# A change to a kernel

A Trainium2 kernel in Tile for eight cores. Each change is traced through the code before it is run; then its result is given, and at the end why.

## The inputs

From the reference program:

~~~python
D_MODEL = 1024
BATCH = 1
SEQ = 512
DEPTH = 2
N_A_LAYERS = DEPTH // 2
N_B_LAYERS = DEPTH - N_A_LAYERS
HEAD_DIM = 64
N_FOX_HEADS = 12
FOX_WIDTH = N_FOX_HEADS * HEAD_DIM
N_DIFF_HEADS = 6
DIFF_QK_WIDTH = N_DIFF_HEADS * 2 * HEAD_DIM
DIFF_V_WIDTH = N_DIFF_HEADS * 2 * HEAD_DIM
N_MEM = 256
N_MEM_HEADS = 4
MEM_WIDTH = N_MEM_HEADS * HEAD_DIM
MIX_WIDTH = FOX_WIDTH + MEM_WIDTH
A_IN_WIDTH = 3 * FOX_WIDTH + N_FOX_HEADS + MEM_WIDTH
B_IN_WIDTH = DIFF_QK_WIDTH + MEM_WIDTH
SHARED_KV_WIDTH = DIFF_QK_WIDTH + DIFF_V_WIDTH
D_FF = -(-8 * D_MODEL // (3 * 256)) * 256
BLOCK_Q = 128
ROPE_THETA = 10000.0
NORM_EPS = 1e-6
kernel_name = "yoco_fox_diffattn_hybrid"
_drawn_inputs = setup_float32
def setup_float32(seed: int = 0) -> dict:
    key = jax.random.key(0)
    ks = jax.random.split(key, 20)
    def nrm(k, shape, fan_in):
        return jax.random.normal(k, shape, jnp.float32) * (fan_in ** -0.5)
    def gain(k, shape):
        return 1.0 + 0.02 * jax.random.normal(k, shape, jnp.float32)
    return {
        "x": jax.random.normal(ks[0], (BATCH, SEQ, D_MODEL), jnp.float32),
        "mem": jax.random.normal(ks[1], (BATCH, N_MEM, D_MODEL), jnp.float32),
        "attn_norm_g": gain(ks[2], (DEPTH, D_MODEL)),
        "mem_norm_g": gain(ks[3], (DEPTH, D_MODEL)),
        "w_mem_kv": nrm(ks[4], (DEPTH, D_MODEL, 2 * MEM_WIDTH), D_MODEL),
        "w_out": nrm(ks[5], (DEPTH, MIX_WIDTH, D_MODEL), MIX_WIDTH),
        "ffn_norm_g": gain(ks[6], (DEPTH, D_MODEL)),
        "w_gate_up": nrm(ks[7], (DEPTH, D_MODEL, 2 * D_FF), D_MODEL),
        "w_down": nrm(ks[8], (DEPTH, D_FF, D_MODEL), D_FF),
        "a_w_in": nrm(ks[9], (N_A_LAYERS, D_MODEL, A_IN_WIDTH), D_MODEL),
        "a_b_f": jax.random.uniform(ks[10], (N_A_LAYERS, N_FOX_HEADS), jnp.float32, 1.0, 4.0),
        "b_w_in": nrm(ks[11], (N_B_LAYERS, D_MODEL, B_IN_WIDTH), D_MODEL),
        "b_lambda_q1": 0.1 * jax.random.normal(ks[12], (N_B_LAYERS, HEAD_DIM), jnp.float32),
        "b_lambda_k1": 0.1 * jax.random.normal(ks[13], (N_B_LAYERS, HEAD_DIM), jnp.float32),
        "b_lambda_q2": 0.1 * jax.random.normal(ks[14], (N_B_LAYERS, HEAD_DIM), jnp.float32),
        "b_lambda_k2": 0.1 * jax.random.normal(ks[15], (N_B_LAYERS, HEAD_DIM), jnp.float32),
        "b_subln_g": gain(ks[16], (N_B_LAYERS, 2 * HEAD_DIM)),
        "kv_norm_g": gain(ks[17], (D_MODEL,)),
        "w_kv_shared": nrm(ks[18], (D_MODEL, SHARED_KV_WIDTH), D_MODEL),
        "final_norm_g": gain(ks[19], (D_MODEL,)),
    }
def setup_float32(seed=0):
    import zlib
    import numpy as np
    out = dict(_drawn_inputs(seed))
    spreads = {}
    factors = {'attn_norm_g': 3.397,
     'mem_norm_g': 8.0,
     'b_lambda_q2': 200.0,
     'b_subln_g': 100.36,
     'kv_norm_g': 4.323,
     'final_norm_g': 22.816,
     'ffn_norm_g': 3.648,
     'b_lambda_q1': 2.736}
    for name, (base, spread) in spreads.items():
        noise = np.random.default_rng([zlib.crc32(name.encode()), seed]).standard_normal(out[name].shape)
        drawn = base * np.exp(spread * noise) if base else spread * noise
        out[name] = jnp.asarray(drawn.astype(out[name].dtype))
    for name, factor in factors.items():
        out[name] = (out[name] * factor).astype(out[name].dtype)
    return out
def setup_inputs():
    return {k: jnp.asarray(v).astype(jnp.bfloat16) for k, v in setup_float32(0).items()}
~~~

## The kernel

This version passes the check below.

~~~python
import math
import numpy as np
import ml_dtypes
from concourse import mybir
import concourse.bass as bass
BF = mybir.dt.bfloat16
HF = mybir.dt.float16
F32 = mybir.dt.float32
ALU = mybir.AluOpType
ACT = mybir.ActivationFunctionType
AX = mybir.AxisListType
ds = bass.ds
EPS = 1e-6
G8 = [list(range(8))]
LAMBDA_INIT = 0.8 - 0.6 * math.exp(-0.3)
NEG = -1e30
def input_shard_spec():
    return {"x": (None, ("core_a", "core_b", "hbm"), None)}
def _consts():
    bf = ml_dtypes.bfloat16
    ident = np.eye(128, dtype=np.float32)
    perm = np.zeros((128, 128), np.float32)
    for i in range(128):
        perm[i ^ 32, i] = 1.0
    q = np.arange(128)
    tri = np.where(q[:, None] >= q[None, :], 0.0, NEG).astype(np.float32)
    uo = np.where(q[:, None] <= q[None, :], 1.0, 0.0).astype(np.float32)
    cb = np.concatenate([ident, perm, tri, uo], axis=1).astype(bf)
    msk = np.zeros((2, 128, 256), np.float32)
    for e in range(2):
        rows = 64 * (q // 32) + 32 * e + (q % 32)
        msk[e] = np.where(rows[:, None] >= np.arange(256)[None, :], 0.0, NEG)
    sel = np.zeros((8, 76, 256), np.float32)
    for c in range(8):
        p, e = c // 2, c % 2
        for o in (0, 64):
            sel[c, o + 3 * p + 2 * e, :128] = 1.0
            sel[c, o + 3 * p + 1, 128:] = 1.0
    inv = np.power(10000.0, -np.arange(32, dtype=np.float64) * (2.0 / 64))
    ang = np.arange(512, dtype=np.float64)[None, :] * inv[np.arange(128) % 32][:, None]
    sgn = np.where((np.arange(128) % 64) < 32, -1.0, 1.0)[:, None]
    rope = np.concatenate([np.cos(ang), np.sin(ang) * -sgn], axis=1).astype(np.float32)
    return cb, msk.astype(bf), sel.astype(bf), rope
def kernel(tc, ins, outs):
    nc = tc.nc
    V, S, T, P = nc.vector, nc.scalar, nc.tensor, nc.gpsimd
    out = outs[0]
    cb_d, msk_d, sel_d, rope_d = [
        nc.inline_tensor(a, name=n) for a, n in zip(_consts(), ("cst_cb", "cst_msk", "cst_sel", "cst_rope"))
    ]
    pid = nc.partition_id()
    e_ = pid % 2
    p_ = pid // 2
    own = p_ * 3 + e_ * 2
    sh = p_ * 3 + 1
    ET = mybir.EngineType
    from contextlib import ExitStack
    with ExitStack() as st:
        cp = st.enter_context(tc.sbuf_pool(name="cp", bufs=1))
        wk = st.enter_context(tc.sbuf_pool(name="wk", bufs=2))
        pp = st.enter_context(tc.psum_pool(name="pp", bufs=8))
        st.enter_context(tc.manual_schedule(engines={ET.PE, ET.SP, ET.Activation, ET.DVE, ET.Pool}))
        def ps(shape=(128, 512), dt=F32):
            return pp.tile(list(shape), dt, name="ps", tag="ps")
        def sb(shape, dt, name, **kw):
            return cp.tile(list(shape), dt, name=name, **kw)
        def load(dst, src, eng=None):
            return (eng or nc.sync).dma_start(out=dst, in_=src)
        def wcols(dst, w, off, n):
            return load(dst, w[:, ds(off, n)].rearrange("(k p) c -> p k c", p=128))
        def gate(dma, inst):
            tc.add_manual_dep(dma.ins, inst.ins.name, mybir.DependencyInfo(mybir.DependencyClass.Sync, mybir.DependencyReason.DATA),
                              reason="loads leave the DMA queues to the exchanges")
        x = ins["x"][0]
        wa = ins["a_w_in"][0]
        xo = sb([64, 1024], BF, "xo")
        load(xo[:], x[:, :])
        cb = sb([128, 512], BF, "cb")
        load(cb[:, 0:128], cb_d[:, 0:128])
        gr0 = sb([8, 128], BF, "gr0")
        load(gr0[:], ins["attn_norm_g"][0].rearrange("(a b) -> a b", b=128))
        S.preload_act_table_set("natural_log_exp_and_others")
        bfb = sb([128, 12], BF, "bfb")
        load(bfb[:], ins["a_b_f"][0:1, :].to_broadcast([128, 12]), nc.scalar)
        ident, perm, tri, upper = cb[:, 0:128], cb[:, 128:256], cb[:, 256:384], cb[:, 384:512]
        WV = sb([128, 8, 140], BF, "WVa")
        WK = sb([128, 8, 128], BF, "WKa")
        WQ = sb([128, 8, 128], BF, "WQa")
        load(WV[:, :, 128:140], wa[:, 2304:2316].rearrange("(k p) c -> p k c", p=128))
        mn = sb([128, 2, 1024], BF, "mn")
        load(mn[:], ins["mem"][0].rearrange("(t p) c -> p t c", p=128))
        wcols(WK[:, :, 0:64], wa, own * 64 + 768, 64)
        wcols(WK[:, :, 64:128], wa, sh * 64 + 768, 64)
        epst = sb([128, 1], F32, "epst")
        V.memset(epst[:], EPS)
        wz = sb([128, 512], BF, "wz")
        V.memset(wz[:], 0.0)
        ones = sb([128, 128], BF, "ones")
        V.memset(ones[:], 1.0 / 1024)
        one512 = sb([128, 384], BF, "one512")
        P.memset(one512[:], 1.0)
        ones32 = sb([128, 64], F32, "ones32")
        P.memset(ones32[:], 1.0)
        one1 = sb([1, 1], F32, "one1")
        P.memset(one1[:], 1.0)
        crow = sb([76, 512], HF, "crow")
        P.memset(crow[:], 0.0)
        id16 = sb([128, 128], HF, "id16")
        P.tensor_copy(id16[:], ident)
        def warm(n, cols=512):
            o = ps()
            for _ in range(n):
                T.matmul(o[:, 0:cols], wz[:, 0:128], wz[:, 0:cols], start=True, stop=True)
        def rstd_of(dst, ms):
            S.activation(dst, ms, ACT.Ln, bias=epst[0:dst.shape[0], :])
            return S.activation(dst, dst, ACT.Exp, scale=-0.5)
        AL = "R p S f -> S p R f"
        XT = [sb([128, 4, 2, 8, 64], HF, "XT0", tag="X0")]
        hT = sb([128, 2, 4, 8, 64], HF, "hT", tag="X1")
        RB = [sb([128, 8, 64], F32, f"RB{i}") for i in range(4)]
        RSt = [sb([128, 4, 8, 2, 64], HF, "RS0", tag="RS")]
        warm(3)
        ssx = sb([64, 2], F32, "ssx")
        jk = [wk.tile([64, 512], BF, name=f"jk{i}", tag="b512", bufs=6) for i in range(2)]
        S.activation(jk[0][:], xo[:, 0:512], ACT.Square, scale=1.0 / 32, accum_out=ssx[:, 0:1])
        V.scalar_tensor_tensor(jk[1][:], xo[:, 512:1024], 1.0 / 1024, xo[:, 512:1024], ALU.mult, ALU.mult, accum_out=ssx[:, 1:2])
        g0p = ps((128, 8), BF)
        T.transpose(g0p[:], gr0[:], ident[0:8, 0:8])
        warm(4)
        g0 = sb([128, 8], F32, "g0")
        rx = sb([64, 1], F32, "rx")
        V.tensor_tensor(rx[:], ssx[:, 0:1], ssx[:, 1:2], ALU.add)
        rstd_of(rx[:], rx[:])
        V.tensor_copy(g0[:], g0p[:])
        xh = sb([64, 1024], HF, "xh")
        V.tensor_scalar(xh[:], xo[:], rx[:], None, ALU.mult)
        pt = ps((128, 8, 64), HF)
        for k in range(8):
            T.transpose(pt[:, k, :], xh[:, k * 128:(k + 1) * 128], id16[0:64, 0:64])
        hs = sb([128, 2, 4, 64], HF, "hs")
        with tc.collective(replica_groups=G8, shared_outs=[hT[:]], sems=2) as cc:
            for h in range(2):
                hsi = V.tensor_tensor(hs[:, h], pt[:, 4 * h:4 * h + 4, :], g0[:, 4 * h:4 * h + 4].unsqueeze(2).to_broadcast([128, 4, 64]), ALU.mult)
                i0 = cc.remote_dma_broadcast_einops(hT[:, h], hs[:, h], remote_sem=cc.sems[h], repeat="R p k f -> S p k R f")
                cc.wait_inc(cc.sems[h], i0, acquire=[hT[:, h]])
        gate(wcols(WQ[:, :, 0:64], wa, own * 64, 64), hsi)
        wcols(WQ[:, :, 64:128], wa, sh * 64, 64)
        load(cb[:, 128:512], cb_d[:, 128:512])
        gr = sb([64, 128], BF, "gr")
        GI = dict(a0=0, a1=8, m0=16, m1=24, f0=32, f1=40, kv=48, fin=56)
        for i, n in enumerate(("attn_norm_g", "mem_norm_g", "ffn_norm_g")):
            load(gr[16 * i:16 * i + 16, :], ins[n][:, :].rearrange("l (a b) -> (l a) b", b=128))
        for i, n in enumerate(("kv_norm_g", "final_norm_g")):
            load(gr[48 + 8 * i:56 + 8 * i, :], ins[n][:].rearrange("(a b) -> a b", b=128))
        sel = sb([76, 256], BF, "sel")
        load(sel[:], sel_d[ds(pid, 1), :, :].rearrange("a p c -> p (a c)"))
        msk = sb([128, 256], BF, "msk")
        load(msk[:], msk_d[ds(e_, 1), :, :].rearrange("a p c -> p (a c)"))
        wcols(WV[:, :, 0:64], wa, own * 64 + 1536, 64)
        wcols(WV[:, :, 64:128], wa, sh * 64 + 1536, 64)
        WMK = [sb([128, 8, 128], BF, f"wmk{l}") for l in range(2)]
        WM = sb([128, 8, 64], BF, "WMa")
        def load_wmk(l):
            wcols(WMK[l][:, :, 0:64], ins["w_mem_kv"][l], p_ * 64, 64)
            wcols(WMK[l][:, :, 64:128], ins["w_mem_kv"][l], p_ * 64 + 256, 64)
        load_wmk(0)
        wcols(WM[:], wa, p_ * 64 + 2316, 64)
        load_wmk(1)
        WOa = sb([128, 8, 1024], BF, "WOa", tag="WO")
        wo = ins["w_out"][0]
        wo12 = wo[0:768, :].rearrange("(p m d) c -> m d p c", m=3, d=64)
        for h in range(2):
            load(WOa[0:64, 4 * h:4 * h + 4:2, :], wo12[0, :, 2 * h:2 * h + 2, :])
            load(WOa[0:64, 4 * h + 1:4 * h + 4:2, :], wo12[2, :, 2 * h:2 * h + 2, :])
            load(WOa[64:128, 2 * h:2 * h + 2, :], wo12[1, :, 2 * h:2 * h + 2, :])
            load(WOa[64:128, 4 + 2 * h:6 + 2 * h, :], wo[768 + 128 * h:896 + 128 * h, :].rearrange("(t p) c -> p t c", p=64))
        MJ = (128, 128, 96)
        GU = [sb([128, 8, 704], BF, f"GU{l}") for l in range(2)]
        WD = [sb([128, 3, 1024], BF, f"WD{l}") for l in range(2)]
        def load_gu(l, ks=(0, 4)):
            w = ins["w_gate_up"][l]
            return [load(GU[l][:, k:k + 4, 352 * h:352 * h + 352],
                         w[128 * k:128 * k + 512, ds(pid * 352 + 2816 * h, 352)].rearrange("(k p) c -> p k c", p=128))
                    for k in ks for h in range(2)]
        def load_wd(l):
            w = ins["w_down"][l]
            load(WD[l][:, 0:2, :], w[ds(pid * 352, 256), :].rearrange("(j p) c -> p j c", p=128))
            load(WD[l][0:96, 2, :], w[ds(pid * 352 + 256, 96), :])
        load_gu(0)
        wb, wkv = ins["b_w_in"][0], ins["w_kv_shared"]
        WKb = sb([128, 8, 128], BF, "WKb")
        WQb = sb([128, 8, 128], BF, "WQb")
        WMb = sb([128, 8, 64], BF, "WMb")
        WVb = sb([128, 8, 256], BF, "WVb")
        CR = sb([128, 512], F32, "CR")
        SR = sb([128, 512], F32, "SR")
        def load_b():
            first = wcols(WVb[:, :, 0:128], wkv, (own // 2) * 128 + 768, 128)
            wcols(WVb[:, :, 128:256], wkv, (sh // 2) * 128 + 768, 128)
            wcols(WKb[:, :, 0:64], wkv, own * 64, 64)
            wcols(WKb[:, :, 64:128], wkv, sh * 64, 64)
            wcols(WQb[:, :, 0:64], wb, own * 64, 64)
            wcols(WQb[:, :, 64:128], wb, sh * 64, 64)
            wcols(WMb[:], wb, p_ * 64 + 768, 64)
            return first
        sg = sb([128, 1], BF, "sg")
        lam4 = sb([128, 4, 64], BF, "lam4")
        def load_small():
            load(CR[:], rope_d[:, 0:512])
            load(SR[:], rope_d[:, 512:1024])
            load(sg[:], ins["b_subln_g"][0].rearrange("(a b) -> a b", b=1))
            for i, n in enumerate(("b_lambda_q1", "b_lambda_k1", "b_lambda_q2", "b_lambda_k2")):
                load(lam4[:, i, :], ins[n][0:1, :].to_broadcast([128, 64]))
        WOb = None
        def load_wob():
            wo1 = ins["w_out"][1]
            first = None
            for h in range(6):
                d = load(WOb[:, h, :], wo1[128 * h:128 * h + 128, :])
                first = first or d
            for h in range(2):
                load(WOb[64 * h:64 * h + 64, 6:8, :], wo1[768 + 128 * h:896 + 128 * h, :].rearrange("(t p) c -> p t c", p=64))
            return first
        def bcast_rows(rs, n):
            o = ps((n, 128 * len(rs)))
            for t, r in enumerate(rs):
                d = wk.tile([128, 128], F32, name="d32", bufs=2)
                V.tensor_scalar(d[:], ident, r[:], None, ALU.mult)
                T.matmul(o[:, 128 * t:128 * t + 128], ones32[:, 0:n], d[:], start=True, stop=True)
            return o
        MT = sb([128, 8, 256], BF, "MT")
        rm = []
        def tr8(src, idn, dt):
            pt = ps((128, 8, 128), dt)
            for k in range(8):
                T.transpose(pt[:, k, :], src[:, k * 128:(k + 1) * 128], idn)
            return pt
        def pre_mem_t(t):
            pt = tr8(mn[:, t, :], ident, BF)
            d = MT[:, :, 128 * t:128 * t + 128]
            junk = wk.tile([128, 1024], BF, name="junk", bufs=2)
            ss = wk.tile([128, 1], F32, name="ss", bufs=2)
            r_ = sb([128, 1], F32, f"rm{t}")
            if t:
                S.copy(d, pt[:])
                V.scalar_tensor_tensor(junk[:], mn[:, t, :], 1.0 / 1024, mn[:, t, :], ALU.mult, ALU.mult, accum_out=ss[:])
            else:
                V.tensor_copy(d, pt[:])
                S.activation(junk[:], mn[:, t, :], ACT.Square, scale=1.0 / 32, accum_out=ss[:])
            rstd_of(r_[:], ss[:])
            rm.append(r_)
        warm(1)
        pre_mem_t(0)
        pre_mem_t(1)
        warm(4)
        def hk(k):
            return hT[:, k // 4, k % 4]
        kps, fps = ps((128, 8, 64)), ps((128, 4, 12))
        for h in range(2):
            for t in range(4):
                for k in range(4 * h, 4 * h + 4):
                    T.matmul(fps[:, t, :], hk(k)[:, 2 * t:2 * t + 2, :], WV[:, k, 128:140],
                             start=(k == 0 and t == 0), stop=(k == 7), skip_group_check=True)
            for k in range(4 * h, 4 * h + 4):
                T.matmul(kps[:], WK[:, k, :], hk(k), start=(k == 0), stop=(k == 7))
        zf = sb([128, 4, 12], F32, "zf")
        V.tensor_tensor(zf[:], fps[:], bfb[:].unsqueeze(1).to_broadcast([128, 4, 12]), ALU.add)
        az = sb([128, 48], F32, "az")
        zff = zf[:].rearrange("p a b -> p (a b)")
        S.activation(az[:], zff, ACT.Abs)
        S.activation(az[:], az[:], ACT.Exp, scale=-1.0)
        S.activation(az[:], az[:], ACT.Ln, bias=1.0)
        zm = sb([128, 48], F32, "zm")
        V.tensor_scalar(zm[:], zff, -1.0, 0.0, ALU.mult, ALU.max)
        KTa = sb([128, 512], HF, "KTa")
        S.copy(KTa[:], kps[:].rearrange("p a b -> p (a b)"))
        nlf = sb([128, 48], F32, "nlf")
        V.tensor_tensor(nlf[:], zm[:], az[:], ALU.add)
        nlh = sb([128, 4, 12], HF, "nlh")
        nhf = nlh[:].rearrange("p a b -> p (a b)")
        V.tensor_copy(nhf, nlf[:])
        nll = sb([128, 4, 12], HF, "nll")
        V.tensor_tensor(nll[:].rearrange("p a b -> p (a b)"), nlf[:], nhf, ALU.subtract)
        ncs = ps((12, 512))
        for b in range(4):
            for i, w in enumerate((nlh, nll)):
                T.matmul(ncs[:, 128 * b:128 * b + 128], w[:, b, :], upper, start=(b == 0 and i == 0), stop=(b == 3 and i == 1), skip_group_check=True)
                if b < 3:
                    T.matmul(ncs[:, 128 * b + 128:512], w[:, b, :], one512[:, 0:384 - 128 * b], start=False, stop=False, skip_group_check=True)
        def proj(w, n, rhs_of, N=512, shape=None):
            o = ps((n, N) if shape is None else shape)
            for k in range(8):
                T.matmul(o[:], w[:, k, 0:n], rhs_of(k), start=(k == 0), stop=(k == 7))
            return o
        qps = proj(WQ, 128, hk, shape=(128, 8, 64))
        S.copy(crow[0:12, :], ncs[:])
        V.tensor_tensor(crow[64:76, :], ncs[:], crow[0:12, :], ALU.subtract)
        QOa = sb([64, 512], HF, "QOa")
        V.tensor_scalar(QOa[:], qps[0:64].rearrange("p a b -> p (a b)"), 0.125, None, ALU.mult)
        QSa = sb([128, 8, 32], HF, "QSa")
        V.tensor_scalar(QSa[64:128], qps[64:128, :, ds(e_ * 32, 32)], 0.125, None, ALU.mult)
        Va = sb([128, 4, 128], HF, "Va")
        def v_tile(t):
            v = ps((128, 128))
            for k in range(8):
                T.matmul(v[:], hk(k)[:, 2 * t:2 * t + 2, :], WV[:, k, 0:128], start=(k == 0), stop=(k == 7))
            (S.copy if t % 2 else V.tensor_copy)(Va[:, t, :], v[:])
        def sub32(ap):
            return ap.rearrange("p (b s) -> p b s", s=64)[:, :, ds(e_ * 32, 32)]
        class Tile_:
            pass
        def mk_tile(q, kT, nk, biases, vof, dv, part0, evac):
            a = Tile_()
            a.q, a.kT, a.nk, a.biases, a.vof, a.dv, a.p0, a.evac = q, kT, nk, biases, vof, dv, part0, evac
            return a
        def st_scores(a):
            nk = a.nk
            a.s = s = ps()
            T.matmul(s[:, 0:nk], a.q, a.kT, start=True, stop=not a.biases)
            for i, (l, r, c0) in enumerate(a.biases):
                T.matmul(s[:, c0:nk], l, r, start=False, stop=(i == len(a.biases) - 1))
        def st_max(a):
            nk, s = a.nk, a.s
            a.nm = wk.tile([128, 1], F32, name="nm", bufs=6)
            V.tensor_reduce(a.nm[:], s[:, 0:nk], AX.X, ALU.max, negate=True)
            a.pr = wk.tile([128, 512], HF, name="pr", bufs=4)
            a.rs = wk.tile([128, 1], F32, name="rsum", bufs=6)
            S.activation(a.pr[:, 0:nk], s[:, 0:nk], ACT.Exp, bias=a.nm[:], accum_out=a.rs[:])
        def st_diag(a):
            V.reciprocal(a.rs[:], a.rs[:])
            a.dg = wk.tile([128, 128], HF, name="dg", bufs=4)
            V.tensor_scalar(a.dg[:], id16[:], a.rs[:], None, ALU.mult)
        def st_transpose(a, i):
            nk = a.nk
            pt = ps()
            for b in range(nk // 128):
                T.matmul(pt[:, 128 * b:128 * b + 128], a.pr[:, 128 * b:128 * b + 128], a.dg[:], start=True, stop=True)
            a.pT = wk.tile([128, 512], HF, name="pT", bufs=3)
            S.copy(a.pT[:, 0:nk], pt[:, 0:nk])
        def st_av(a, i):
            nb = a.nk // 128
            y = ps((128, 128))
            yv = y[a.p0:a.p0 + a.dv, :]
            for b in range(nb):
                T.matmul(yv, a.vof(b), a.pT[:, 128 * b:128 * b + 128], start=(b == 0), stop=(b == nb - 1))
            a.done = a.evac(yv, S if i % 2 else V)
        def attention(tiles, depth=1):
            n = len(tiles)
            def scores(i):
                if i < n:
                    st_scores(tiles[i])
            for i in range(depth):
                scores(i)
            for i in range(n + 4):
                if i < n:
                    if tiles[i].pre:
                        tiles[i].pre()
                    scores(i + depth)
                    st_max(tiles[i])
                if 0 <= i - 1 < n:
                    st_diag(tiles[i - 1])
                if 0 <= i - 2 < n:
                    st_transpose(tiles[i - 2], i)
                if 0 <= i - 3 < n:
                    st_av(tiles[i - 3], i)
        Tile_.pre = None
        def cpy(eng, dst, src):
            if eng is S:
                return S.copy(dst, src)
            return V.tensor_copy(dst, src)
        YO = sb([64, 8, 64], HF, "YO")
        YS = sb([128, 8, 2, 32], HF, "YS")
        def evac_sh(dst):
            return lambda y, eng: cpy(eng, dst, y.rearrange("p (b i) -> p b i", i=32))
        def evac_own(Y, t):
            return lambda y, eng: cpy(eng, Y[:, 2 * t:2 * t + 2, :], y.rearrange("p (s f) -> p s f", f=64))
        MQh = sb([64, 256], HF, "MQh")
        MQl = sb([64, 256], HF, "MQl")
        mkh = [sb([64, 256], HF, f"mk{l}") for l in range(2)]
        mkl0 = sb([64, 256], HF, "mkl0")
        mv = [sb([128, 2, 64], HF, f"mv{l}") for l in range(2)]
        gall = sb([128, 64], F32, "gall")
        gq = sb([128, 8], F32, "gq")
        Rm = sb([64, 256], F32, "Rm")
        wkh = sb([128, 8, 64], HF, "wkh")
        wkl = sb([128, 8, 64], HF, "wkl")
        def pre_gains():
            gps = ps((128, 64), BF)
            T.transpose(gps[:], gr[:], ident[0:64, 0:64])
            V.tensor_copy(gall[:], gps[:])
            V.tensor_scalar(gq[:], gall[:, 8:16], 0.125, None, ALU.mult)
        def gain_b(o, n):
            return gall[:, o:o + 8].unsqueeze(2).to_broadcast([128, 8, n])
        def pre_mq():
            mps = proj(WM, 64, lambda k: hk(k)[:, :, ds(e_ * 32, 32)], shape=(64, 8, 32))
            mf = mps[:].rearrange("p a b -> p (a b)")
            S.activation(MQh[:], mf, ACT.Copy, scale=0.125)
            V.scalar_tensor_tensor(MQl[:], mf, 0.125, MQh[:], ALU.mult, ALU.subtract)
        def pre_wk():
            w32 = sb([128, 8, 64], F32, "wk32")
            P.tensor_tensor(w32[:], WMK[0][:, :, 0:64], gain_b(GI["m0"], 64), ALU.mult)
            P.tensor_copy(wkh[:], w32[:])
            P.tensor_tensor(wkl[:], w32[:], wkh[:], ALU.subtract)
            fold(WMK[0], "m0", P, slice(64, 128))
            fold(WMK[1], "m1", P)
        def fold(w, g, eng=P, cols=slice(None)):
            g_ = gq if g == "q" else gall
            o = 0 if g == "q" else GI[g]
            h = w[:].bitcast(HF)
            n = w[:, 0, cols].shape[1]
            eng.tensor_tensor(h[:, :, cols], w[:, :, cols], g_[:, o:o + 8].unsqueeze(2).to_broadcast([128, 8, n]), ALU.mult)
            return h
        def memk_mm(l, kp, ws, ks):
            for k in ks:
                for i, w in enumerate(ws):
                    T.matmul(kp[:], w[:, k, 0:64], MT[:, k, :], start=(k + i == 0), stop=(k == 7 and i == len(ws) - 1))
        def memk_end(l, kp):
            wh = WMK[l][:].bitcast(HF)
            if l == 0:
                k32 = sb([64, 256], F32, "mk32")
                V.tensor_tensor(k32[:], kp[:], Rm[:], ALU.mult)
                S.copy(mkh[0][:], k32[:])
                V.tensor_tensor(mkl0[:], k32[:], mkh[0][:], ALU.subtract)
            else:
                V.tensor_tensor(mkh[1][:], kp[:], Rm[:], ALU.mult)
            vp = ps((128, 2, 64))
            for t in range(2):
                for k in range(8):
                    T.matmul(vp[:, t, :], MT[:, k, 128 * t:128 * t + 128], wh[:, k, 64:128], start=(k == 0), stop=(k == 7))
            for t in range(2):
                S.activation(mv[l][:, t, :], vp[:, t, :], ACT.Copy, scale=rm[t][:])
        memk = {}
        def pre_memk0(stage):
            if stage == 0:
                memk["p"] = ps((64, 256))
            if stage < 2:
                memk_mm(0, memk["p"], [wkh, wkl], range(4 * stage, 4 * stage + 4))
            if stage == 1:
                Rp = bcast_rows(rm, 64)
                V.tensor_copy(Rm[:], Rp[:])
                memk_end(0, memk["p"])
        def memk1():
            kp = ps((64, 256))
            memk_mm(1, kp, [WMK[1][:].bitcast(HF)], range(8))
            memk_end(1, kp)
        tl = []
        for t in (3, 2, 1, 0):
            nk = 128 * (t + 1)
            tl.append(mk_tile(QOa[:, 128 * t:128 * t + 128], KTa[0:64, 0:nk], nk,
                              [(sel[:, 0:128], crow[:, 0:nk], 0), (ident, tri, nk - 128)],
                              lambda b: Va[:, b, 0:64], 64, 0, evac_own(YO, t)))
        qs = QSa[64:128].rearrange("p b i -> p (b i)")
        for t in (1, 0):
            nk = 256 * (t + 1)
            tl.append(mk_tile(qs[:, 128 * t:128 * t + 128], KTa[64:128, 0:nk], nk,
                              [(sel[:, 128:256], crow[:, 0:nk], 0), (ident, msk[:], nk - 256)],
                              lambda b: Va[:, b, 64:128], 64, 64, evac_sh(YS[64:128, 4 * t:4 * t + 4, 0, :])))
        for t in range(2):
            qsl = slice(128 * t, 128 * t + 128)
            tl.append(mk_tile(MQh[:, qsl], mkh[0][:], 256, [(MQl[:, qsl], mkh[0][:], 0), (MQh[:, qsl], mkl0[:], 0)],
                              lambda b: mv[0][:, b, :], 64, 64, evac_sh(YS[64:128, 4 * t:4 * t + 4, 1, :])))
        pre_gains()
        pre_wk()
        def pre1():
            v_tile(0)
            v_tile(1)
        def pre2():
            v_tile(2)
            v_tile(3)
        tl[1].pre = pre1
        tl[2].pre = pre2
        tl[3].pre = pre_mq
        tl[4].pre = lambda: pre_memk0(0)
        tl[5].pre = lambda: pre_memk0(1)
        attention(tl)
        Z = sb([128, 8, 64], HF, "Z")
        xoT = sb([128, 8, 64], BF, "xoT")
        def gather_piece(cc, sem, j, pcs, resid, xf, xb, XT_, ssp, goff, tag):
            xfj = xf[:, 2 * j:2 * j + 2, :]
            if goff is None:
                V.tensor_tensor(xb[:, j], pcs, resid, ALU.add)
            else:
                V.tensor_tensor(xfj, pcs, resid, ALU.add)
                V.tensor_tensor(xb[:, j], xfj, gall[:, goff + 2 * j:goff + 2 * j + 2].unsqueeze(2).to_broadcast([128, 2, 64]), ALU.mult)
            inc = cc.remote_dma_broadcast_einops(XT_[:, j], xb[:, j], remote_sem=sem, repeat="R p k f -> S p k R f")
            cc.wait_inc(sem, inc, acquire=[XT_[:, j]])
            if goff is None:
                V.tensor_tensor(xfj, pcs, resid, ALU.add)
            sq = wk.tile([128, 2, 64], BF, name="sq", bufs=4)
            S.activation(sq[:], xfj, ACT.Square)
            return sq
        def ss_piece(ssp, sq, j):
            for k in range(2):
                T.matmul(ssp[:], ones, sq[:, k, :], start=(j + k == 0), stop=(j == 3 and k == 1))
        last_r = [None]
        def rstd_send(cc, sem, ssp, RB_, name):
            ra = sb([128, 64], F32, name)
            last_r[0] = rstd_of(ra[:], ssp[:])
            inc = cc.remote_dma_broadcast_einops(RB_[:], ra[:], remote_sem=sem, repeat="R p f -> S p R f")
            cc.wait_inc(sem, inc, acquire=[RB_[:]])
        def residual_and_gather(cc, sems, name, wout, resid, XT_, RB_, goff):
            xf = sb([128, 8, 64], F32, f"{name}f", tag="xf", bufs=2)
            xb = sb([128, 4, 2, 64], HF, f"{name}b", tag="xb", bufs=2)
            ssp = ps((128, 64))
            sqs = []
            for j in range(4):
                o = wout(j)
                sqs.append(gather_piece(cc, sems[j], j, o[:], resid[:, 2 * j:2 * j + 2, :], xf, xb, XT_, ssp, goff, name))
                if j:
                    ss_piece(ssp, sqs[j - 1], j - 1)
            ss_piece(ssp, sqs[3], 3)
            rstd_send(cc, sems[4], ssp, RB_, f"{name}r")
            return xf
        def ffn(cc, sems, l, name, XT_, RB_, resid, XTn, RBn, goff, mid=None, fill=lambda j, h: None):
            A = [wk.tile([128, 8, 64], HF, name=f"act{j}", bufs=1) for j in range(3)]
            def gu_mm(g, u, j, k):
                m = MJ[j]
                r = XT_[:, k // 2, k % 2]
                T.matmul(g[:], GU[l][:, k, 128 * j:128 * j + m], r, start=(k == 0), stop=(k == 7))
                T.matmul(u[:], GU[l][:, k, 352 + 128 * j:352 + 128 * j + m], r, start=(k == 0), stop=(k == 7))
            def g_act(g, j):
                m = MJ[j]
                gs = wk.tile([128, 8, 64], F32, name="gs", tag="f512", bufs=4)
                V.tensor_tensor(gs[0:m], g[:], RB_[0:m], ALU.mult)
                sl = wk.tile([128, 8, 64], HF, name="sl", tag="b512", bufs=6)
                S.activation(sl[0:m], gs[0:m], ACT.Silu)
                return sl
            def u_act(u, sl, j):
                m = MJ[j]
                us = wk.tile([128, 8, 64], HF, name="us", tag="b512", bufs=6)
                V.tensor_tensor(us[0:m], u[:], RB_[0:m], ALU.mult)
                V.tensor_tensor(A[j][0:m], sl[0:m], us[0:m], ALU.mult)
            if mid:
                mid()
            gu = [(ps((MJ[j], 8, 64)), ps((MJ[j], 8, 64))) for j in range(2)]
            for kk in range(0, 8, 2):
                for j in range(2):
                    for k in (kk, kk + 1):
                        gu_mm(*gu[j], j, k)
            for j in range(2):
                u_act(gu[j][1], g_act(gu[j][0], j), j)
            m = MJ[2]
            g2, u2 = ps((m, 8, 64)), ps((m, 8, 64))
            for w0, o in ((0, g2), (352, u2)):
                for k in range(8):
                    T.matmul(o[:], GU[l][:, k, w0 + 256:w0 + 352], XT_[:, k // 2, k % 2], start=(k == 0), stop=(k == 7))
            u_act(u2, g_act(g2, 2), 2)
            S.preload_act_table_set("natural_log_exp_and_others")
            xf = sb([128, 8, 64], F32, f"{name}f", tag="xf", bufs=2)
            xb = sb([128, 4, 2, 64], HF, f"{name}b", tag="xb", bufs=2)
            PD = sb([128, 4, 8, 2, 64], HF, f"PD{l}", tag="PD")
            RS = RSt[l]
            dn = [None] * 8
            def down(m, js):
                if dn[m] is None:
                    dn[m] = ps((128, 8, 64))
                for j in js:
                    T.matmul(dn[m][:], WD[l][0:MJ[j], j, 128 * m:128 * m + 128], A[j][0:MJ[j]], start=(j == 0), stop=(j == 2))
            def down_out(m):
                d = PD[:, m // 2, :, m % 2, :]
                if m in (1, 3, 5):
                    V.tensor_copy(d, dn[m][:])
                else:
                    S.copy(d, dn[m][:])
                if m % 2:
                    j = m // 2
                    f = lambda ap: ap.rearrange("p r m f -> p r (m f)")
                    inc = cc.remote_dma_broadcast_einops(f(RS[:, j]), f(PD[:, j]), remote_sem=sems[j], rearrange=AL)
                    cc.wait_inc(sems[j], inc, acquire=[RS[:, j]])
            sqs = []
            ssp = [None]
            def reduce_piece(j):
                o = ps((128, 2, 64))
                for r in range(8):
                    T.matmul(o[:], id16[:], RS[:, j, r], start=(r == 0), stop=(r == 7))
                if ssp[0] is None:
                    ssp[0] = ps((128, 64))
                sqs.append(gather_piece(cc, sems[4 + j], j, o[:], resid[:, 2 * j:2 * j + 2, :], xf, xb, XTn, ssp[0], goff, name))
            for m in range(4):
                down(m, (0, 1))
            for m in range(4):
                down(m, (2,))
                down_out(m)
            for m in range(4, 6):
                down(m, (0, 1, 2))
                down_out(m)
            reduce_piece(0)
            for m in range(6, 8):
                down(m, (0, 1, 2))
                down_out(m)
            reduce_piece(1)
            ss_piece(ssp[0], sqs[0], 0)
            reduce_piece(2)
            ss_piece(ssp[0], sqs[1], 1)
            fill(0, 0)
            reduce_piece(3)
            ss_piece(ssp[0], sqs[2], 2)
            ss_piece(ssp[0], sqs[3], 3)
            rstd_send(cc, sems[8], ssp[0], RBn, f"{name}r")
            fill(0, 1)
            for j in range(1, 4):
                fill(j, 0)
                fill(j, 1)
            return xf
        def wout_a(j):
            o = ps((128, 2, 64))
            for mm in range(2):
                m = 2 * j + mm
                for t in range(8):
                    T.matmul(o[:, mm, :], WOa[:, t, 128 * m:128 * m + 128], Z[:, t, :], start=(t == 0), stop=(t == 7))
            return o
        pt = ps((128, 8, 64), BF)
        for k in range(8):
            T.transpose(pt[:, k, :], xo[:, k * 128:(k + 1) * 128], ident[0:64, 0:64])
        S.copy(xoT[:], pt[:])
        with tc.collective(replica_groups=G8, shared_outs=[Z[:], XT[0][:], RB[0][:]], sems=7) as cc:
            i2 = cc.remote_dma_broadcast_einops(Z[0:64], YO[:], remote_sem=cc.sems[1], rearrange=AL)
            cc.wait_inc(cc.sems[1], i2, acquire=[Z[0:64]])
            i1 = cc.remote_dma_broadcast_einops(Z[64:128].rearrange("p (t r) f -> p t (r f)", t=2), YS[64:128], remote_sem=cc.sems[0],
                                                rearrange="R p S t i -> S p t (R i)")
            cc.wait_inc(cc.sems[0], i1, acquire=[Z[64:128]])
            memk1()
            x1f = residual_and_gather(cc, cc.sems[2:7], "x1", wout_a, xoT, XT[0], RB[0], GI["f0"])
        gate(load_b(), last_r[0])
        load_wd(0)
        load_small()
        WKbh = fold(WKb, "kv")
        WQbh = fold(WQb, "q")
        WMbh = fold(WMb, "q")
        WVbh = WVb[:].bitcast(HF)
        def fold_v():
            for k in range(8):
                S.activation(WVbh[:, k, :], WVb[:, k, :], ACT.Copy, scale=gall[:, GI["kv"] + k:GI["kv"] + k + 1])
        XT.append(sb([128, 4, 2, 8, 64], HF, "XT1", tag="X1"))
        bp = {}
        def proj_b(j, half):
            if not bp:
                bp["k"], bp["q"], bp["m"] = ps((128, 8, 64)), ps((128, 8, 64)), ps((64, 8, 32))
                bp["v"] = [ps((128, 2, 256)) for _ in range(2)]
            X = XT[1]
            for w, o in ((WKbh, bp["k"]), (WQbh, bp["q"])) if half == 0 else ():
                for k in (2 * j, 2 * j + 1):
                    T.matmul(o[:], w[:, k, :], X[:, j, k % 2], start=(k == 0), stop=(k == 7))
            if half == 0:
                return
            for k in (2 * j, 2 * j + 1):
                T.matmul(bp["m"][:], WMbh[:, k, :], X[:, j, k % 2, :, ds(e_ * 32, 32)], start=(k == 0), stop=(k == 7))
            for k in (2 * j, 2 * j + 1):
                for t in range(4):
                    T.matmul(bp["v"][t // 2][:, t % 2, :], X[:, j, k % 2, 2 * t:2 * t + 2, :], WVbh[:, k, :],
                             start=(k == 0 and t % 2 == 0), stop=(k == 7), skip_group_check=True)
        with tc.collective(replica_groups=G8, shared_outs=[XT[1][:], RB[1][:], RSt[0][:]], sems=9) as cc:
            x2f = ffn(cc, cc.sems, 0, "x2", XT[0], RB[0], x1f, XT[1], RB[1], None, mid=fold_v, fill=proj_b)
        R2 = RB[1]
        WOb = sb([128, 8, 1024], BF, "WOb", tag="WO")
        gate(load_wob(), last_r[0])
        load_gu(1)
        load_wd(1)
        lt = sb([128, 2, 64], F32, "lt")
        lv = lam4[:].rearrange("p (a b) d -> p a b d", b=2)
        P.tensor_tensor(lt[:], lv[:, :, 0, :], lv[:, :, 1, :], ALU.mult)
        ls = sb([128, 2], F32, "ls")
        V.tensor_reduce(ls[:], lt[:], AX.X, ALU.add)
        S.activation(ls[:], ls[:], ACT.Exp)
        nlam = sb([128, 1], F32, "nlam")
        V.tensor_tensor(nlam[:], ls[:, 1:2], ls[:, 0:1], ALU.subtract)
        V.tensor_scalar(nlam[:], nlam[:], -LAMBDA_INIT, None, ALU.add)
        sgf = sb([128, 1], F32, "sgf")
        V.tensor_scalar(sgf[:], sg[:], 1.0 - LAMBDA_INIT, None, ALU.mult)
        R2f = R2[:].rearrange("p r f -> p (r f)")
        def cols_of(R_, name):
            Rf = R_[:].rearrange("p r f -> p (r f)")
            rcp = ps((128, 4))
            for t in range(4):
                T.matmul(rcp[:, t:t + 1], Rf[0:1, 128 * t:128 * t + 128], one1[:], start=True, stop=True)
            RC = sb([128, 4], F32, name)
            V.tensor_copy(RC[:], rcp[:])
            return RC
        KTb = sb([128, 512], HF, "KTb")
        QOb = sb([64, 512], HF, "QOb")
        QSb = sb([128, 8, 32], HF, "QSb")
        MQb = sb([64, 8, 32], HF, "MQb")
        Vb = sb([128, 4, 256], HF, "Vb")
        rots = []
        for raw in (bp["k"], bp["q"]):
            rf = raw[:].rearrange("p a b -> p (a b)")
            t1 = wk.tile([128, 512], HF, name="t1", tag="b512", bufs=6)
            V.tensor_tensor(t1[:], rf, CR[:], ALU.mult)
            t2 = wk.tile([128, 512], HF, name="t2", tag="b512", bufs=6)
            V.tensor_tensor(t2[:], rf, SR[:], ALU.mult)
            rot = ps()
            T.matmul(rot[:], id16[:], t1[:], start=True, stop=False)
            T.matmul(rot[:], perm, t2[:], start=False, stop=True)
            rots.append(rot)
        V.tensor_tensor(MQb[:], bp["m"][:], R2[0:64, :, ds(e_ * 32, 32)], ALU.mult)
        V.tensor_tensor(KTb[:], rots[0][:], R2f, ALU.mult)
        V.tensor_tensor(QSb[64:128], sub32(rots[1][64:128, :]), R2[64:128, :, ds(e_ * 32, 32)], ALU.mult)
        V.tensor_tensor(QOb[:], rots[1][0:64, :], R2f[0:64], ALU.mult)
        def v_scale():
            RC = cols_of(R2, "RC")
            for t in range(4):
                S.activation(Vb[:, t, :], bp["v"][t // 2][:, t % 2, :], ACT.Copy, scale=RC[:, t:t + 1])
        YOb = sb([128, 8, 64], HF, "YOb")
        YSb = sb([128, 8, 32], HF, "YSb")
        YMb = sb([64, 8, 32], HF, "YMb")
        mqb = MQb[:].rearrange("p b i -> p (b i)")
        tl = []
        for t in range(2):
            tl.append(mk_tile(mqb[:, 128 * t:128 * t + 128], mkh[1][:], 256, [], lambda b: mv[1][:, b, :], 64, 0,
                              evac_sh(YMb[:, 4 * t:4 * t + 4, :])))
        qs = QSb[64:128].rearrange("p b i -> p (b i)")
        for t in (1, 0):
            nk = 256 * (t + 1)
            tl.append(mk_tile(qs[:, 128 * t:128 * t + 128], KTb[64:128, 0:nk], nk, [(ident, msk[:], nk - 256)],
                              lambda b: Vb[:, b, 128:256], 128, 0, evac_sh(YSb[:, 4 * t:4 * t + 4, :])))
        for t in (3, 2, 1, 0):
            nk = 128 * (t + 1)
            tl.append(mk_tile(QOb[:, 128 * t:128 * t + 128], KTb[0:64, 0:nk], nk, [(ident, tri, nk - 128)],
                              lambda b: Vb[:, b, 0:128], 128, 0, evac_own(YOb, t)))
        tl[2].pre = v_scale
        attention(tl)
        XT.append(sb([128, 4, 2, 8, 64], HF, "XT2", tag="X0"))
        ZO = sb([128, 8, 64], HF, "ZO")
        ZS = sb([128, 4, 64], HF, "ZS")
        ZM = sb([64, 4, 64], HF, "ZM")
        with tc.collective(replica_groups=G8, shared_outs=[ZO[:], ZS[:], ZM[:], XT[2][:], RB[2][:]], sems=8) as cc:
            i0 = cc.remote_dma_broadcast_einops(ZM[:].rearrange("p r f -> p (r f)"), YMb[:], remote_sem=cc.sems[0], rearrange="R p S i -> S p (R i)")
            cc.wait_inc(cc.sems[0], i0, acquire=[ZM[:]])
            i1 = cc.remote_dma_broadcast_einops(ZS[:].rearrange("p r f -> p (r f)"), YSb[:], remote_sem=cc.sems[1], rearrange="R p S i -> S p (R i)")
            cc.wait_inc(cc.sems[1], i1, acquire=[ZS[:]])
            i2 = cc.remote_dma_broadcast_einops(ZO[:], YOb[:], remote_sem=cc.sems[2], rearrange=AL)
            cc.wait_inc(cc.sems[2], i2, acquire=[ZO[:]])
            ZM2 = sb([128, 2, 64], HF, "ZM2")
            V.tensor_copy(ZM2[0:64], ZM[:, 0:2, :])
            V.tensor_copy(ZM2[64:128], ZM[:, 2:4, :])
            wob = []
            for j in range(4):
                o = ps((128, 2, 64))
                for mm in range(2):
                    m = 2 * j + mm
                    for t in range(2):
                        T.matmul(o[:, mm, :], WOb[:, 6 + t, 128 * m:128 * m + 128], ZM2[:, t, :], start=(mm + t == 0), stop=False, skip_group_check=True)
                wob.append(o)
            warm(4)
            yd = sb([128, 6, 64], F32, "yd")
            zo = ZO[:].rearrange("p (u c) f -> p u c f", c=4)
            zs = ZS[:].rearrange("p (u c) f -> p u c f", c=2)
            ydv = yd[:].rearrange("p (u c) f -> p u c f", c=3)
            for u in range(2):
                V.scalar_tensor_tensor(ydv[:, u, 0, :], zs[:, u, 0, :], nlam[:], zo[:, u, 0, :], ALU.mult, ALU.add)
                V.scalar_tensor_tensor(ydv[:, u, 1, :], zo[:, u, 2, :], nlam[:], zo[:, u, 1, :], ALU.mult, ALU.add)
                V.scalar_tensor_tensor(ydv[:, u, 2, :], zo[:, u, 3, :], nlam[:], zs[:, u, 1, :], ALU.mult, ALU.add)
            YN = sb([128, 6, 64], HF, "YN")
            ysb = sb([128, 6, 64], BF, "ysb")
            yr = sb([128, 6, 64], F32, "yr")
            hv = [slice(0, 3), slice(3, 6)]
            f2 = lambda t, h: t[:, hv[h], :]
            yss = []
            for h in range(2):
                S.activation(f2(ysb, h), f2(yd, h), ACT.Square, scale=math.sqrt(8.0))
                y_ = ps((128, 3, 64))
                T.matmul(y_[:], ones[:], f2(ysb, h), start=True, stop=True)
                yss.append(y_)
            for h in range(2):
                rstd_of(f2(yr, h), yss[h][:])
                V.scalar_tensor_tensor(f2(YN, h), f2(yd, h), sgf[:], f2(yr, h), ALU.mult, ALU.mult)
            def wout_b(j):
                o = wob[j]
                for mm in range(2):
                    m = 2 * j + mm
                    for t in range(6):
                        T.matmul(o[:, mm, :], WOb[:, t, 128 * m:128 * m + 128], YN[:, t, :], start=False, stop=(t == 5), skip_group_check=True)
                return o
            x3f = residual_and_gather(cc, cc.sems[3:8], "x3", wout_b, x2f, XT[2], RB[2], GI["f1"])
        XF = sb([128, 4, 2, 8, 64], HF, "XF", tag="X1")
        RSt.append(sb([128, 4, 8, 2, 64], HF, "RS1", tag="RS"))
        with tc.collective(replica_groups=G8, shared_outs=[XF[:], RB[3][:], RSt[1][:]], sems=9) as cc:
            ffn(cc, cc.sems, 1, "x4", XT[2], RB[2], x3f, XF, RB[3], GI["fin"])
        FO = sb([128, 4, 1024], BF, "FO", tag="X0")
        pts = [ps((128, 8, 128), HF) for _ in range(4)]
        for j in range(4):
            for t in range(4):
                for k in (2 * j, 2 * j + 1):
                    T.transpose(pts[t][:, k, :], XF[:, j, k % 2, 2 * t:2 * t + 2, :].rearrange("p a b -> p (a b)"), id16[:])
        RF = cols_of(RB[3], "RF")
        for t in range(4):
            pf = pts[t][:].rearrange("p a b -> p (a b)")
            V.tensor_scalar(FO[:, t, 0:640], pf[:, 0:640], RF[:, t:t + 1], None, ALU.mult)
            S.activation(FO[:, t, 640:1024], pf[:, 640:1024], ACT.Copy, scale=RF[:, t:t + 1])
            nc.sync.dma_start(out=out[0, 128 * t:128 * t + 128, :], in_=FO[:, t, :])
~~~

## The check

Each version is built for the chip and then run in the instruction-level simulator with its race detector on. The run must end, and the outputs must be finite and agree with the reference within bounds. A version can fail by a data race, a semaphore race, a deadlock, NaN or inf, wrong values, a read of memory that it has not written, or a refusal by the build. The simulator fills memory that was never written with NaN and refuses most reads of bytes that still belong to an earlier tile. Tile gives a tile its slot at its first write; tiles of one tag take their slots in the order in which the code first writes them, while other ready work may be reordered; a deadlock over slots is found when the kernel is built.

## Change 1, to the kernel above

~~~diff
--- before.py
+++ after.py
@@ -106,6 +106,8 @@
         crow = sb([76, 512], HF, "crow")
         P.memset(crow[:], 0.0)
         id16 = sb([128, 128], HF, "id16")
+        ones16 = sb([128, 128], HF, "ones16")
+        P.memset(ones16[:], 1.0)
         P.tensor_copy(id16[:], ident)
         def warm(n, cols=512):
             o = ps()
@@ -304,7 +306,7 @@
             v = ps((128, 128))
             for k in range(8):
                 T.matmul(v[:], hk(k)[:, 2 * t:2 * t + 2, :], WV[:, k, 0:128], start=(k == 0), stop=(k == 7))
-            (S.copy if t % 2 else V.tensor_copy)(Va[:, t, :], v[:])
+            S.copy(Va[:, t, :], v[:])
         def sub32(ap):
             return ap.rearrange("p (b s) -> p b s", s=64)[:, :, ds(e_ * 32, 32)]
         class Tile_:
@@ -319,61 +321,58 @@
             T.matmul(s[:, 0:nk], a.q, a.kT, start=True, stop=not a.biases)
             for i, (l, r, c0) in enumerate(a.biases):
                 T.matmul(s[:, c0:nk], l, r, start=False, stop=(i == len(a.biases) - 1))
+            a.t = t = ps()
+            for b in range(nk // 128):
+                o = t[:, 128 * b:128 * b + 128]
+                T.matmul(o, a.kT[:, 128 * b:128 * b + 128], a.q, start=(b == 0), stop=False, skip_group_check=True)
+                for l, r, c0 in a.biases:
+                    c = 128 * b - c0
+                    if c >= 0:
+                        T.matmul(o, r[:, c:c + 128], l, start=False, stop=False, skip_group_check=True)
         def st_max(a):
-            nk, s = a.nk, a.s
             a.nm = wk.tile([128, 1], F32, name="nm", bufs=6)
-            V.tensor_reduce(a.nm[:], s[:, 0:nk], AX.X, ALU.max, negate=True)
-            a.pr = wk.tile([128, 512], HF, name="pr", bufs=4)
-            a.rs = wk.tile([128, 1], F32, name="rsum", bufs=6)
-            S.activation(a.pr[:, 0:nk], s[:, 0:nk], ACT.Exp, bias=a.nm[:], accum_out=a.rs[:])
-        def st_diag(a):
-            V.reciprocal(a.rs[:], a.rs[:])
+            V.tensor_reduce(a.nm[:], a.s[:, 0:a.nk], AX.X, ALU.max, negate=True)
             a.dg = wk.tile([128, 128], HF, name="dg", bufs=4)
-            V.tensor_scalar(a.dg[:], id16[:], a.rs[:], None, ALU.mult)
-        def st_transpose(a, i):
+            V.tensor_scalar(a.dg[:], id16[:], a.nm[:], None, ALU.mult)
+        def st_exp(a):
             nk = a.nk
-            pt = ps()
-            for b in range(nk // 128):
-                T.matmul(pt[:, 128 * b:128 * b + 128], a.pr[:, 128 * b:128 * b + 128], a.dg[:], start=True, stop=True)
+            T.matmul(a.t[:, 0:nk], ones16[:], a.dg[:].unsqueeze(1).to_broadcast([128, nk // 128, 128]), start=False, stop=True,
+                     skip_group_check=True)
             a.pT = wk.tile([128, 512], HF, name="pT", bufs=3)
-            S.copy(a.pT[:, 0:nk], pt[:, 0:nk])
+            S.activation(a.pT[:, 0:nk], a.t[:, 0:nk], ACT.Exp)
         def st_av(a, i):
             nb = a.nk // 128
-            y = ps((128, 128))
-            yv = y[a.p0:a.p0 + a.dv, :]
-            for b in range(nb):
-                T.matmul(yv, a.vof(b), a.pT[:, 128 * b:128 * b + 128], start=(b == 0), stop=(b == nb - 1))
-            a.done = a.evac(yv, S if i % 2 else V)
-        def attention(tiles, depth=1):
+            y = ps((128, 2, 128))
+            yv = y[a.p0:a.p0 + a.dv]
+            for h in range(2):
+                for b in range(nb):
+                    T.matmul(yv[:, h, :], ones16[:, 0:a.dv] if h else a.vof(b), a.pT[:, 128 * b:128 * b + 128],
+                             start=(b + h == 0), stop=(b == nb - 1), skip_group_check=True)
+            sm = wk.tile([128, 128], F32, name="sm", bufs=3)[a.p0:a.p0 + a.dv]
+            S.copy(sm, yv[:, 1, :])
+            a.done = a.evac(yv[:, 0, :], sm)
+        def attention(tiles):
             n = len(tiles)
-            def scores(i):
-                if i < n:
-                    st_scores(tiles[i])
-            for i in range(depth):
-                scores(i)
-            for i in range(n + 4):
+            st_scores(tiles[0])
+            for i in range(n + 2):
                 if i < n:
                     if tiles[i].pre:
                         tiles[i].pre()
-                    scores(i + depth)
                     st_max(tiles[i])
+                if i + 1 < n:
+                    st_scores(tiles[i + 1])
+                if i < n:
+                    st_exp(tiles[i])
                 if 0 <= i - 1 < n:
-                    st_diag(tiles[i - 1])
-                if 0 <= i - 2 < n:
-                    st_transpose(tiles[i - 2], i)
-                if 0 <= i - 3 < n:
-                    st_av(tiles[i - 3], i)
+                    st_av(tiles[i - 1], i)
         Tile_.pre = None
-        def cpy(eng, dst, src):
-            if eng is S:
-                return S.copy(dst, src)
-            return V.tensor_copy(dst, src)
         YO = sb([64, 8, 64], HF, "YO")
         YS = sb([128, 8, 2, 32], HF, "YS")
         def evac_sh(dst):
-            return lambda y, eng: cpy(eng, dst, y.rearrange("p (b i) -> p b i", i=32))
+            return lambda y, s: V.tensor_tensor(dst, y.rearrange("p (b i) -> p b i", i=32), s.rearrange("p (b i) -> p b i", i=32), ALU.divide)
         def evac_own(Y, t):
-            return lambda y, eng: cpy(eng, Y[:, 2 * t:2 * t + 2, :], y.rearrange("p (s f) -> p s f", f=64))
+            return lambda y, s: V.tensor_tensor(Y[:, 2 * t:2 * t + 2, :], y.rearrange("p (s f) -> p s f", f=64),
+                                                s.rearrange("p (s f) -> p s f", f=64), ALU.divide)
         MQh = sb([64, 256], HF, "MQh")
         MQl = sb([64, 256], HF, "MQl")
         mkh = [sb([64, 256], HF, f"mk{l}") for l in range(2)]
~~~

### Trace

1. Hunks, in the diff's order.
   - Constants: a new `ones16` [128,128] fp16 tile in `cp`, with a `P.memset` to 1.0 before the `id16` copy.
   - `v_tile`: all four copies into `Va` now run on ScalarE.
   - `st_scores`: a second PSUM tile `a.t` (tag `ps`) takes the transposed scores, with each bias transposed.
   - `st_max`: keeps the negated max; `dg` becomes `id16` times `nm`. `pr` and `rsum` go.
   - `st_exp` is new: a matmul of `ones16` with a broadcast `dg`, then Exp into `pT`. `st_diag` and `st_transpose` go.
   - `st_av`: `y` becomes [128,2,128], with values in half 0 and row sums in half 1; a new `sm` (fp32, bufs=3) is added.
   - `attention`: a shorter pipeline, where `st_av` runs at distance 1 instead of 3.
   - `evac_sh`/`evac_own`: a divide on VectorE instead of a copy.

2. `ones16`. Its writer is `P.memset(ones16[:], 1.0)`, early in the program under that name. Its readers are `st_exp` and `st_av`. It is fp16, as are `dg` and `pT`. It adds 256 B per partition and `sm` adds 3 × 512 B, while four 1 KiB `pr` slots leave. Space closes.

3. Transposed scores. The old form gives s[q,c] = Σ l[k,q] r[k,c]. The new one, `T.matmul(o, r[:, c:c + 128], l, ...)`, gives t[c,q] = Σ r[k,c] l[k,q], which is the same number transposed. Causal tile with nk=512: `tri` has c0=384. For b=0, c=-384 and it is skipped; for b=3, c=0 and it is applied. Shared tile with nk=512: `msk` has c0=256, so b=2 takes columns 0:128 and b=3 takes 128:256. `crow` has c0=0, so block b takes its own 128 columns. Memory tile: `mkh` and `mkl0` are 256 wide, with b=0 and b=1 in range. The indices close.

4. Does `a.t` lose a partial sum to the flags? Only b=0 has `start=True`. By the Trainium skill's PSUM page that clears the bits of the whole bank on the written quadrants, and a later matmul without the flag overwrites where the bit is clear and adds where it is set. Blocks 1..3 begin on clear columns, overwrite, then add. The `st_exp` matmul with `start=False` finds every column set and adds. This closes.

5. The shift. Σ_k ones16[k,c]·dg[k,q] = nm[q], rounded to fp16. The same shift reaches every key of one query, and both the sum and the value product come from the same `pT`, so the division cancels the rounding. Masked entries stay near -1e30 and Exp gives 0. The output is [128, nk] while the moving operand is [128, nk/128, 128] with a zero step; the element counts agree (512 = 4 × 128). Whether the builder wants equal ranks is not printed, so nothing rests on it.

6. `st_av` on PSUM and operands. h=0, b=0 starts the bank; h=1, b=0 meets clear bits in columns 128..255 and overwrites. `sm` is written by `S.copy` before the divide reads it. The divide has one PSUM input, `yv[:, 0, :]`, and one SBUF input, so the limit of one PSUM tensor input holds. Shared tiles have p0=64 for `y`, `sm` and `YS[64:128]`. This closes.

7. PSUM slots, eight. One dense stretch of the first attention: `t4`, `y2`, `p`, `s5`, `t5`, `y3`, with `t4` used by `st_exp(4)` right after `s5`, `t5`. `memk["p"]` lives from i=4 into i=5 across `s5`, `t5`, `y3`, `Rp`, six tiles in all, some already freed. In the second attention two `bp["v"]` banks stay held until `v_scale` at i=2, beside `s2`, `t2`, one `y` and `rcp`. The count stays under eight, so no slot cycle shows.

8. The `pre` hooks against the new pipeline distance. The first attention's hooks are not edited: `tl[1].pre = pre1`, `tl[2].pre = pre2`, `tl[3].pre = pre_mq`, `tl[4].pre = lambda: pre_memk0(0)`, `tl[5].pre = lambda: pre_memk0(1)`. Scores of tile 6 are issued at i=5 after `pre_memk0(1)`, which writes `mkh[0]` and `mkl0` through `memk_end`; `MQh` comes at i=3. Those scores close.

9. Who writes `Va` before the first `st_av`? `pre1` is `v_tile(0)`, `v_tile(1)`; `pre2` is `v_tile(2)`, `v_tile(3)`. The old loop called `st_av(tiles[i - 3], i)`, so tile 0 was consumed at i=3, after `pre2` at i=2. The new loop by hand:
   - before the loop: `st_scores(0)`;
   - i=0: no pre, `st_max(0)`, `st_scores(1)`, `st_exp(0)`;
   - i=1: `pre1` writes `Va[:, 0, :]` and `Va[:, 1, :]`; `st_max(1)`, `st_scores(2)`, `st_exp(1)`, then `st_av(tiles[0])`;
   - i=2: `pre2` writes `Va[:, 2, :]` and `Va[:, 3, :]`; later `st_av(tiles[1])`.

10. Does tile 0 need blocks 2 and 3? The first list is built by `for t in (3, 2, 1, 0)`, so tile 0 has t=3, nk=512 and nb=4. Its `vof` is `lambda b: Va[:, b, 0:64]`, and `st_av` runs b over 0..3. At i=1 the matmuls with b=2 and b=3 read `Va[:, 2, 0:64]` and `Va[:, 3, 0:64]`, whose only writers come an iteration later.

11. Could scheduling put the write first? The kernel traces under `manual_schedule` for all five engines, and the dependencies come from the access history in code order: the read precedes the write, so the later ScalarE copy waits for the matmul, not the reverse. On PE the projection matmuls of `v_tile(2)` also stand after the read. `Va` is its own `cp` tile with bufs=1 and nothing else fills blocks 2 and 3. The bytes are unwritten at the read on every schedule.

12. The second attention: `tl[2].pre = v_scale` writes all of `Vb` at i=2. Tiles 0 and 1 read `mv[1]`, written in `memk1`; tile 2 reads `Vb` at i=3. The last trip, i=n+1, is empty and tile n-1 is consumed at i=n. These close. In the first attention, tile 6 reads `mv[0]` at i=7, after i=5. This closes too.

13. Weighing. Algebra, flags, slots and operands hold. The certain fault is the first `st_av`, which reads half of `Va` before `v_tile(2)` and `v_tile(3)` have written it. Any NaN in `YO` would be its consequence; the unwritten read comes first. The forecast is a read of memory never written, with NaN as the nearest other label.

Verdict before the run: it reads memory that it has not written, or goes out of bounds (chance of passing: 3 in 100).

### Result

The version read memory that it had not written, or went out of bounds.

~~~text
concourse.bass_interp.WorkerFailure: Worker process crashed during simulation: 1 (exit code 1), 2 (exit code 1), 3 (exit code 1), 4 (exit code 1), 5 (exit code 1), 6 (exit code 1), 7 (exit code 1), 8 (exit code 1)
Worker 1 raised RuntimeError: Attempt to read data for sbuf tensor Va_373 (id: 72) accessed memory that's uninitialized
(The other workers' errors are in this exception's `raised`, and on stderr.)
~~~

## Trying a fix

Steps 9 to 11 found it. `Va_373` in the message is the tile `Va`; `st_av(tiles[0])` reads its blocks 2 and 3 before `pre2` writes them. All four blocks must precede that call, so each V hook moves one tile earlier, keeping the shortened pipeline.

~~~diff
--- before.py
+++ after.py
@@ -467,6 +467,6 @@
             v_tile(2)
             v_tile(3)
-        tl[1].pre = pre1
-        tl[2].pre = pre2
+        tl[0].pre = pre1
+        tl[1].pre = pre2
         tl[3].pre = pre_mq
         tl[4].pre = lambda: pre_memk0(0)
~~~

Blocks 0 and 1 of `Va` are now written at i=0 and blocks 2 and 3 at i=1, before `st_av(tiles[0])` in the same trip. Each `v` tile is copied out at once, beside at most `s`, `t` and another `v`, so eight PSUM slots suffice. The first Exp was already ahead of the failing read. The remaining risk is a value or build-order fault in the divide or in the half-bank row sums, which no completed run has shown. Chance of passing: 84 in 100.

The patched version stopped with an error in the simulator.

~~~text
concourse.bass_interp.WorkerFailure: Worker process crashed during simulation: 1 (exit code 1), 2 (exit code 1), 3 (exit code 1), 4 (exit code 1), 5 (exit code 1), 6 (exit code 1), 7 (exit code 1), 8 (exit code 1)
Worker 1 raised NotImplementedError: DVE TensorTensor wait:S[Activation_88]>=21 out=[dt.float16@YO_374_set+384:[[512, 64], [1, 128]]] in=[dt.float32@ps_488_set:[[256, 64], [1, 128]], dt.float32@sm_497_set:[[128, 64], [1, 128]]] op=AluOpType.divide  layer=timed_kernel: divide has no VectorE implementation on trn2 (neuron-cc rejects it); use GpSimd
(The other workers' errors are in this exception's `raised`, and on stderr.)
~~~

### A second try, on top of the first

The first fault is gone: tile 0 now reaches its evacuation, and a second fault shows that the unwritten read had hidden. The message names a DVE TensorTensor with op divide, which VectorE does not have on trn2. Its output is `YO` at offset 384, which is 2·3·64, so it is tile 0 with t=3 in `evac_own`; its inputs are `ps`, in PSUM, and `sm`. The change put `ALU.divide` there in place of a copy, and the same slip stands in `evac_sh`. The repair has to divide by the row sums with supported instructions. The message's hint of GpSimd does not fit, because that engine cannot access PSUM and `y` lies there. `V.reciprocal`, which the passing kernel used for its row sums, can write `sm` in place of `S.copy`, and both evacuations then multiply.

~~~diff
--- before.py
+++ after.py
@@ -350,5 +350,5 @@
                              start=(b + h == 0), stop=(b == nb - 1), skip_group_check=True)
             sm = wk.tile([128, 128], F32, name="sm", bufs=3)[a.p0:a.p0 + a.dv]
-            S.copy(sm, yv[:, 1, :])
+            V.reciprocal(sm, yv[:, 1, :])
             a.done = a.evac(yv[:, 0, :], sm)
         def attention(tiles):
@@ -370,8 +370,8 @@
         YS = sb([128, 8, 2, 32], HF, "YS")
         def evac_sh(dst):
-            return lambda y, s: V.tensor_tensor(dst, y.rearrange("p (b i) -> p b i", i=32), s.rearrange("p (b i) -> p b i", i=32), ALU.divide)
+            return lambda y, s: V.tensor_tensor(dst, y.rearrange("p (b i) -> p b i", i=32), s.rearrange("p (b i) -> p b i", i=32), ALU.mult)
         def evac_own(Y, t):
             return lambda y, s: V.tensor_tensor(Y[:, 2 * t:2 * t + 2, :], y.rearrange("p (s f) -> p s f", f=64),
-                                                s.rearrange("p (s f) -> p s f", f=64), ALU.divide)
+                                                s.rearrange("p (s f) -> p s f", f=64), ALU.mult)
         MQh = sb([64, 256], HF, "MQh")
         MQl = sb([64, 256], HF, "MQl")
~~~

No divide is left. The reciprocal takes one PSUM input and writes fp32 `sm` in SBUF; the multiply takes one input from each, all on the same partitions. Each row sum contains the maximum's term, near 1 after the rounded shift, so no reciprocal of zero arises. No tile or slot is added. What remains open is the second attention and the output values, which no run of this version has reached; the algebra of steps 3 to 5 supports them. Chance of passing: 85 in 100.

The patched version passed the check.

The run passed, so values and order agree in the simulator (the patched version was not run on a chip). Both faults are cured: `Va` is full before its first reader, and no divide is left. The transposed scores and the shorter pipeline stay. The row-sum evacuation moves from ScalarE to VectorE, and the value projections stand earlier in PE order. All four calls of `v_tile` in `tl[1].pre` would also precede that reader.

## Why change 1 failed

The first rule is the check's own: for most reads, a byte must have a writer ahead of its read, and the access history takes that order from the code. In the passing kernel `st_av` ran at distance 3, so tile 0 was consumed at i=3, after `pre2` at i=2; moving it to distance 1 took that protection away.

A chip would be harmed too (not run): the Trainium skill's TensorE page says that matmuls complete in program order, so the projection of `v_tile(2)`, which stands after the read, cannot supply the bytes, and whatever lay there enters `YO`.

The second rule came out only once the first fault was gone, and its source is the simulator's refusal: an elementwise divide of two tensors has no VectorE implementation on trn2. The passing kernel kept clear of it by taking `V.reciprocal` of the row sums and scaling `id16` with the result, so its evacuations were plain copies.

The trace in hindsight. Steps 9 to 11 decided the first fault: the hand-run loop, nb=4, and the access order on PE.

The second fault was missed. Step 6 checked the divide for its PSUM and SBUF inputs and for partitions, and closed it without asking whether VectorE has the operation; step 13 then says that the operands hold. The input count was right, but the operation was not available.

One count in step 7 is false. It says "across `s5`, `t5`, `y3`, `Rp`, six tiles in all"; with `memk["p"]` the tiles it names are five. The conclusion of under eight is unaffected.

Step 5 left open whether the builder accepts the zero-step broadcast operand; the version was built and simulated, so that doubt closes. The transposed scores and accumulation flags of steps 3 and 4 are kept by the patched version, which agreed with the reference.

To carry over. When a software pipeline's consuming stage is moved to an earlier trip, rerun the unedited `pre` hooks by trip number and check that every block the first, longest tile reads is written before it. When a change brings in an operation that the kernel did not use before, check that its engine has it, not only that its operands are legal.
